# A change to a kernel

A Trainium2 kernel in Tile. Each change is traced through the code before it is run; then its result is given, and at the end why.

## The inputs

From the reference program:

~~~python
D_MODEL = 1024
BATCH = 1
SEQ = 1024
DEPTH = 1
N_MEM = 256
EPS = 1e-6
HEAD_DIM = 64
DIL_PATTERNS = ((128, 1), (512, 4), (2048, 16))
N_GROUPS = len(DIL_PATTERNS)
ATTN_SLOTS = 4
ATTN_HEADS = N_GROUPS * ATTN_SLOTS
ATTN_WIDTH = ATTN_HEADS * HEAD_DIM
ATTN_OUT = ATTN_SLOTS * HEAD_DIM
ROT_DIM = HEAD_DIM // 4
ROPE_THETA = 500000.0
CONV_WIDTH = 768
CONV_K = 3
MEM_HEADS = 4
MEM_HEAD_DIM = 128
MEM_WIDTH = MEM_HEADS * MEM_HEAD_DIM
N_BRANCH = 3
IN_SIZES = (ATTN_WIDTH, ATTN_WIDTH, ATTN_WIDTH, CONV_WIDTH, CONV_WIDTH, CONV_WIDTH,
            MEM_WIDTH, N_BRANCH * D_MODEL)
IN_COLS = sum(IN_SIZES)
IN_SPLITS = tuple(int(c) for c in np.cumsum(IN_SIZES)[:-1])
N_EXPERT_GROUPS = 4
EXPERTS_PER_GROUP = 8
N_EXPERTS = N_EXPERT_GROUPS * EXPERTS_PER_GROUP
TOP_K = 2
EXPERT_FF = 512
MOE_BLOCK = 256
kernel_name = 'hybrid_dilated_conv_mem_hmoe_block'
~~~

The reference program's inputs, by name, type and shape:

~~~text
x: float32 [1, 1024, 1024]
mem: float32 [1, 256, 1024]
positions: int32 [1, 1024]
g_mix: float32 [1, 1024]
g_mem: float32 [1, 1024]
w_in: float32 [1, 1024, 8192]
g_qn_attn: float32 [1, 64]
g_kn_attn: float32 [1, 64]
w_conv: float32 [1, 3, 768]
w_mem_kv: float32 [1, 1024, 1024]
g_qn_mem: float32 [1, 128]
g_kn_mem: float32 [1, 128]
w_proj_attn: float32 [1, 256, 1024]
w_proj_conv: float32 [1, 768, 1024]
w_proj_mem: float32 [1, 512, 1024]
w_out: float32 [1, 1024, 1024]
g_ffn: float32 [1, 1024]
w_router_group: float32 [1, 1024, 4]
b_router_group: float32 [1, 4]
w_router_expert: float32 [1, 1024, 32]
b_router_expert: float32 [1, 32]
w_gate: float32 [1, 32, 1024, 512]
w_up: float32 [1, 32, 1024, 512]
w_down: float32 [1, 32, 512, 1024]
~~~

## The kernel

This version passes the check below. Parts that the changes do not touch are left out, as marked.

~~~python
import math
from fractions import Fraction
from contextlib import ExitStack
import numpy as np
import concourse.bass as bass
import concourse.tile as tile
from concourse import mybir
from concourse.masks import make_identity
from concourse._compat import with_exitstack
F32 = mybir.dt.float32
F32R = mybir.dt.float32r
BF = mybir.dt.bfloat16
I32 = mybir.dt.int32
U32 = mybir.dt.uint32
AF = mybir.ActivationFunctionType
OP = mybir.AluOpType
AX = mybir.AxisListType
PSUM = bass.MemoryType.PSUM
DRAM = bass.MemoryType.DRAM
P = 128
S = 1024
D = 1024
NT = S // P
KT = D // P
# ... lines 25 to 32 left out
NE = 32
EFF = 512
CAP = 128
# ... lines 36 to 39 left out
class WStream:
    def __init__(self, nc, raw, hl, raw_bufs, hl_bufs):
        self.nc, self.raw, self.hl = nc, raw, hl
        self.raw_bufs, self.hl_bufs = raw_bufs, hl_bufs
        self.specs, self.raws, self.parts = [], {}, {}
        self.n_raw = self.n_split = self.n_done = 0
    def add(self, shape, loads):
        self.specs.append((shape, loads))
        return len(self.specs) - 1
# ... lines 49 to 52 left out
        t = self.raw.tile([P, 512], F32, name="wraw", tag="wraw")
        for lo, hi, sh, src in loads:
# ... lines 55 to 58 left out
        self.raws[i] = t[:, :n]
# ... lines 60 to 66 left out
        t = self.hl.tile([P, 2, 512], F32R, name="whl", tag="whl")
        self.nc.scalar.activation(t[:, 0, :n], r, AF.Copy)
        self.nc.vector.tensor_tensor(t[:, 1, :n], r, t[:, 0, :n].bitcast(F32), OP.subtract)
        self.parts[i] = t
# ... lines 71 to 76 left out
    def get(self, i):
        while self.n_split <= i:
            assert self.n_split < self.n_done + self.hl_bufs
            self._split()
        return self.parts[i]
    def done(self, i):
        assert i == self.n_done
        self.n_done += 1
        self.parts.pop(i)
        self.pump()
    def pump(self, k=1):
        while k > 0 and self.n_split < min(len(self.specs), self.n_done + self.hl_bufs):
            self._split()
            k -= 1
class Emit:
    def __init__(self):
        self.t = 0
        self.q = []
        self.hooks = []
    def later(self, n, fn):
        self.q.append((self.t + n, len(self.q), fn))
    def _due(self, all_=False):
        while True:
            for k, (t, _, fn) in enumerate(self.q):
                if all_ or t <= self.t:
                    self.q.pop(k)
# ... lines 103 to 112 left out
    def flush(self):
        while self.q:
# ... lines 115 to 117 left out
def tile_hybrid_block(ctx, tc, x, mem, positions, g_mix, g_mem, w_in, g_qn_attn, g_kn_attn,
                      w_conv, w_mem_kv, g_qn_mem, g_kn_mem, w_proj_attn, w_proj_conv,
                      w_proj_mem, w_out, g_ffn, w_rg, b_rg, w_re, b_re, w_gate, w_up, w_down,
                      out):
    nc = tc.nc
    ctx.enter_context(tc.manual_schedule())
# ... lines 124 to 128 left out
    w_gate, w_up, w_down = w_gate[0], w_up[0], w_down[0]
    const = ctx.enter_context(tc.tile_pool(name="const", bufs=1))
    small = ctx.enter_context(tc.tile_pool(name="small", bufs=3))
    bigA = ctx.enter_context(tc.tile_pool(name="bigA", bufs=4))
    bigB = ctx.enter_context(tc.tile_pool(name="bigB", bufs=4))
    r8 = ctx.enter_context(tc.tile_pool(name="r8", bufs=6))
    m8 = ctx.enter_context(tc.tile_pool(name="m8", bufs=2))
    mm = ctx.enter_context(tc.tile_pool(name="mm", bufs=4, space=PSUM))
    tr = ctx.enter_context(tc.tile_pool(name="tr", bufs=2, space=PSUM))
    sm = ctx.enter_context(tc.tile_pool(name="sm", bufs=2, space=PSUM))
    dram = ctx.enter_context(tc.tile_pool(name="dram", bufs=1, space=DRAM))
    stat_d = dram.tile([S, 3, 8], F32, name="stat_d")
    hbuf = dram.tile([S, D], F32, name="hbuf")
    ybuf = dram.tile([2 * S, D], F32, name="ybuf")
    kv_d = dram.tile([P, 2 * D], F32, name="kv_d")
    E = Emit()
    def a8(name, dt=F32):
        return bigA.tile([P, 2, 1024], dt, name=name, tag="a8")
# ... lines 147 to 150 left out
    def trb(name="trb"):
        return tr.tile([P, 512], F32, name=name, tag="tr")
    def smb(name="smb"):
        return sm.tile([P, 512], F32, name=name, tag="sm")
    def st(shape, name, dt=F32, bufs=None):
        return small.tile(shape, dt, name=name, tag=name, **({"bufs": bufs} if bufs else {}))
    def bc_rows(ap, n):
        return bass.AP(tensor=ap.tensor, offset=ap.offset, ap=[[0, P], [1, n]])
    def rsqrt(ss, n, inv_d):
        a = st([P, n], f"rq_a{n}")
        nc.vector.tensor_scalar(a, ss, inv_d, EPS, op0=OP.mult, op1=OP.add)
        y = st([P, n], f"rq_y{n}")
        nc.vector.tensor_scalar(y.bitcast(I32), a.bitcast(I32), -0.5, float(0x5F3759DF),
                                op0=OP.mult, op1=OP.add)
        t = st([P, n], f"rq_t{n}")
        for _ in range(3):
            nc.vector.scalar_tensor_tensor(t, y, -0.5, y, op0=OP.mult, op1=OP.mult)
            nc.vector.tensor_tensor(t, t, a, OP.mult)
            nc.vector.scalar_tensor_tensor(y, t, 1.5, y, op0=OP.add, op1=OP.mult)
        return y
    def mm3(ps, l, r, first, last):
        (lh, ll), (rh, rl) = l, r
        nc.tensor.matmul(ps, lhsT=lh, rhs=rh, start=first, stop=False)
        nc.tensor.matmul(ps, lhsT=lh, rhs=rl, start=False, stop=False)
        nc.tensor.matmul(ps, lhsT=ll, rhs=rh, start=False, stop=last)
    def split(hi, lo, src, g=None):
        if g is None:
            nc.scalar.activation(hi, src, AF.Copy)
            nc.vector.tensor_tensor(lo, src, hi.bitcast(F32), OP.subtract)
        else:
            nc.scalar.activation(hi, src, AF.Copy, scale=g)
            nc.vector.scalar_tensor_tensor(lo, src, g, hi.bitcast(F32), op0=OP.mult, op1=OP.subtract)
    ident = const.tile([P, P], F32, name="ident")
    make_identity(nc, ident)
    jp = const.tile([P, 256], F32, name="jp")
    nc.gpsimd.iota(jp, pattern=[[1, 256]], base=0, channel_multiplier=-1,
                   allow_small_or_imprecise_dtypes=True)
    wc = const.tile([P, 6, 3], F32, name="wc")
# ... lines 189 to 197 stand in the diff
    W = {}
    def plan_qkv(g):
        W["qk", g] = []
        for kt in range(KT):
            W["qk", g].append(ws.add([2, 256], [
                (0, 256, (256,), w_in_k[:, kt, C_Q + g * 256:C_Q + (g + 1) * 256]),
                (256, 512, (256,), w_in_k[:, kt, C_K + g * 256:C_K + (g + 1) * 256])]))
        W["v", g] = [blk(w_in_k, 2 * c, 2, C_V + g * 256, 256) for c in range(4)]
    def plan_proj(b, wp, nk):
        wpk = wp.rearrange("(k p) c -> p k c", p=P)
        W["proj", b] = []
# ... lines 209 to 212 left out
    def plan_conv():
        W["conv"] = []
        for j in range(6):
            W["conv"].append([ws.add([3, 128], [
                (0, 384, (3, 128),
                 w_in_k[:, kt, C_CONV:C_CONV + 2304].rearrange("p (s c) -> p s c", s=3)
                 [:, :, j * 128:(j + 1) * 128])]) for kt in range(KT)])
    def plan_wide(key, wk, c0):
        W[key] = [blk(wk, kt, 1, c0, 512) for kt in range(KT)]
# ... lines 222 to 239 left out
    hT = [r8.tile([P, 2, S], F32R, name=f"hT{k}", tag="r8") for k in range(6)]
    hT += [m8.tile([P, 2, S], F32R, name=f"hT{k}", tag="m8") for k in range(6, 8)]
    def hcols(kt, sl):
        return hT[kt][:, 0, sl], hT[kt][:, 1, sl]
    def head_norm(pool, ps, g_tile, bufs):
        sq = smb("sq")
        nc.scalar.activation(sq, ps, AF.Square)
        ss = st([P, 4], "ss4")
        nc.vector.tensor_reduce(ss, sq.rearrange("p (h d) -> p h d", d=MH), AX.X, OP.add)
        y = rsqrt(ss, 4, 1.0 / MH)
        qn = pool.tile([P, 4, MH], F32, name="mqn", tag="mqn", bufs=bufs)
        nc.vector.tensor_tensor(qn, ps.rearrange("p (h d) -> p h d", d=MH),
                                y[:, :, None].to_broadcast([P, 4, MH]), OP.mult)
        nc.gpsimd.tensor_tensor(qn, qn, g_tile[:, None, :].to_broadcast([P, 4, MH]), OP.mult)
        return qn
    def row_norm(rows, junk):
        n = len(rows)
        ss = st([P, n], f"ssr{n}")
        for i, r in enumerate(rows):
            nc.scalar.activation(junk, r, AF.Square, accum_out=ss[:, i:i + 1])
        y = rsqrt(ss, n, 1.0 / D)
        for i, r in enumerate(rows):
            nc.vector.tensor_scalar(r, r, y[:, i:i + 1], None, op0=OP.mult)
    xt = [a8("xt") for _ in range(4)]
# ... lines 264 to 269 left out
    ws.start()
    for i in range(4, NT):
        nc.gpsimd.dma_start(xrow[i], x[i * P:(i + 1) * P])
    gT = const.tile([P, 2, KT], F32, name="gT")
# ... lines 274 to 276 left out
    t0 = t0s.enter_context(tc.tile_pool(name="t0", bufs=1))
    junk = t0.tile([P, D], BF, name="junk")
# ... lines 279 to 282 left out
    memv = [m_.rearrange("p s (k m) -> p s k m", k=4) for m_ in memT]
# ... lines 284 to 286 left out
    for kp in range(4):
        p = trb()
        for b_ in range(2):
            for a in range(2):
                kt = 2 * kp + b_
                nc.tensor.transpose(p[:, (2 * b_ + a) * P:(2 * b_ + a + 1) * P],
                                    xm[:, a, kt * P:(kt + 1) * P], ident)
        for b_ in range(2):
            kt = 2 * kp + b_
            v_ = memv[kt // 4]
            split(v_[:, 0, kt % 4], v_[:, 1, kt % 4], p[:, b_ * 256:(b_ + 1) * 256],
                  gT[:, 1, kt:kt + 1])
    def mem_kv(key, m_):
        def u():
            ps = bank()
            for kt in range(KT):
                w = ws.get(W[key][kt])
                v_ = memv[kt // 4]
# ... lines 305 to 324 left out
        for kt in range(KT):
# ... lines 326 to 341 left out
    def rope_tables():
        with tc.tile_pool(name="rt", bufs=1) as rt:
# ... lines 344 to 353 left out
            def parts(unit, bits, n):
# ... lines 355 to 395 left out
    at = ExitStack()
# ... lines 397 to 402 left out
    nc.vector.tensor_scalar(mtmp, jp, 0.0, None, op0=OP.is_ge)
    nc.vector.scalar_tensor_tensor(maskI, jp, 128.0, mtmp, op0=OP.is_le, op1=OP.mult)
# ... lines 405 to 410 left out
    for m_ in (maskI, maskE, mask3):
# ... lines 412 to 416 left out
    def qk_chain(g, t, ps):
        dil = DILS[g]
        sq = smb("sq")
        nc.scalar.activation(sq, ps, AF.Square)
        ss = st([P, 8], "ss8")
# ... lines 422 to 437 left out
        def tp():
# ... lines 439 to 444 left out
            for c, dst in ((0, qT[g]), (1, kT[g])):
                for pr in range(2):
                    src = p[:, (2 * c + pr) * P:(2 * c + pr + 1) * P].rearrange(
# ... lines 448 to 477 left out
        for T in range(NT):
# ... lines 479 to 491 left out
    def softmax_unit(ps, nh, nk, mask, qt, h0, g):
        pt = atp.tile([P, 512], F32, name="pt", tag="pt", bufs=3)
        sg = statg[g]
        for h in range(nh):
            c = slice(h * nk, (h + 1) * nk)
            nc.vector.tensor_tensor_reduce(out=pt[:, c], in0=ps[h], in1=mask, scale=1.0,
                                           scalar=-3e38, op0=OP.add, op1=OP.max,
                                           accum_out=sg[:, qt, 0, h0 + h:h0 + h + 1])
        nb = st([P, 4], "nb")
        nc.vector.tensor_scalar(nb[:, :nh], sg[:, qt, 0, h0:h0 + nh], -0.125, None, op0=OP.mult)
        for h in range(nh):
            c = slice(h * nk, (h + 1) * nk)
            nc.scalar.activation(pt[:, c], pt[:, c], AF.Exp, bias=nb[:, h:h + 1], scale=0.125,
                                 accum_out=sg[:, qt, 1, h0 + h:h0 + h + 1])
# ... lines 506 to 648 left out
        nc.scalar.activation(ee, ee, AF.Exp, scale=0.125)
# ... lines 650 to 657 left out
        for hf in range(2):
# ... lines 659 to 679 left out
    def gate_mm(chunks, jj, o, last):
        pg = bank()
        for kt in range(KT):
# ... lines 683 to 690 left out
        for kt in range(nk):
# ... lines 692 to 700 left out
    def gate0(cb, jj, hf, o, last):
        if len(merged) <= cb:
            merged.append(a8("merged"))
        def u():
            pg = gate_mm(W["gate0"][cb], jj, o, last)
# ... lines 706 to 708 left out
    def proj0(cb, jj, hf, o, last):
        def u():
            pp = proj_mm([W["proj0"][cb]], 2, oT, jj, o, last)
            m_ = merged[cb][:, jj, o]
# ... lines 713 to 715 left out
    def project(b, nk, zT, tp_):
        for cb in range(4):
            gch, pch = W["proj", b][cb]
            for jj, hf, o, last in halves:
                def u(jj=jj, o=o, last=last):
                    pg = gate_mm(gch, jj, o, last)
# ... lines 722 to 724 left out
                    m_ = merged[cb][:, jj, o]
# ... lines 726 to 733 left out
    with tc.tile_pool(name="oT1p", bufs=1) as o1p:
        oT1 = o1p.tile([P, 2, S], F32R, name="oT1")
        with tc.tile_pool(name="ftp", bufs=1) as ftp:
# ... lines 737 to 745 left out
    with tc.tile_pool(name="zp", bufs=1) as zp:
        zT = [b8(f"zT{j}", F32R) for j in range(4)]
        zT += [zp.tile([P, 2, S], F32R, name=f"zT{j}", tag=f"zT{j}") for j in range(4, 6)]
        with tc.tile_pool(name="cvp", bufs=1) as cv:
# ... lines 750 to 752 left out
            for j in range(6):
                cxs = {}
                def cpart(s, hf, j=j):
                    ps = bank()
                    o = slice(hf * 512, (hf + 1) * 512)
                    for kt in range(KT):
                        w = ws.get(W["conv"][j][kt])
                        c = s * P
                        mm3(ps, (w[:, 0, c:c + P], w[:, 1, c:c + P]), hcols(kt, o),
                            kt == 0, kt == KT - 1)
                        if s == 1 and hf == 1:
                            ws.done(W["conv"][j][kt])
                    if s == 0:
                        cxs[hf] = cv.tile([P, 512], F32, name="cx", tag="cx", bufs=2)
                        nc.scalar.activation(cxs[hf], ps, AF.Copy)
                    elif s == 2:
                        nc.vector.tensor_tensor(up[:, 1 + hf * 512:1 + (hf + 1) * 512], ps, cxs[hf],
                                                OP.mult)
                    else:
                        y = cv.tile([P, 512], F32, name="yc", tag="cx", bufs=2)
                        nc.scalar.activation(y, up[:, hf * 512:hf * 512 + 512], AF.Copy,
                                             scale=wc[:, j, 0:1])
                        for kk in (1, 2):
                            nc.vector.scalar_tensor_tensor(y, up[:, hf * 512 + kk:hf * 512 + kk + 512],
# ... lines 777 to 779 left out
                        split(zT[j][:, 0, o], zT[j][:, 1, o], y)
                    ws.pump(2)
                for s in (0, 2, 1):
                    for hf in range(2):
                        E.unit(lambda s=s, hf=hf: cpart(s, hf))
        with tc.tile_pool(name="pjc", bufs=2) as pj:
            project(1, 6, zT, pj)
    mps = ExitStack()
    mp = mps.enter_context(tc.tile_pool(name="mp", bufs=1))
    kvs = mp.tile([P, 2 * D], F32, name="kvs")
    nc.gpsimd.dma_start(kvs, kv_d)
    kmT = kvs[:, 0:D].rearrange("p (h m) -> p h m", h=4)
    vm = kvs[:, D:2 * D].rearrange("p (k c) -> p k c", k=2)
    gqm = mp.tile([P, MH], F32, name="gqm")
    nc.gpsimd.dma_start(gqm, bc_rows(g_qn_mem, MH))
    mpt = mps.enter_context(tc.tile_pool(name="mpt", bufs=2))
    omT = [b8(f"omT{h}", F32R) for h in range(4)]
    mq, mP = {}, {}
    def mem_q(t):
        ps = bank()
        for kt in range(KT):
            w = ws.get(W["qm"][kt])
            mm3(ps, hcols(kt, slice(t * P, (t + 1) * P)), (w[:, 0], w[:, 1]), kt == 0, kt == KT - 1)
            if t == NT - 1:
                ws.done(W["qm"][kt])
        mq[t] = head_norm(mpt, ps, gqm, 2)
    def mem_s(t):
        qn = mq.pop(t)
        p = trb()
        for h in range(4):
            nc.tensor.transpose(p[:, h * P:(h + 1) * P], qn[:, h], ident)
        qm = mpt.tile([P, 4, P], F32, name="qm", tag="qm", bufs=1)
        nc.scalar.activation(qm, p.rearrange("p (h m) -> p h m", h=4), AF.Copy)
        for hp in range(2):
# ... lines 814 to 817 left out
            nb = st([P, 2], "mnb")
            nc.vector.tensor_reduce(nb, sps.rearrange("p (h m) -> p h m", h=2), AX.X, OP.max)
            nc.vector.tensor_scalar(nb, nb, -msc, None, op0=OP.mult)
            pt = mpt.tile([P, 512], F32, name="mpP", tag="mpP", bufs=3)
            dn = st([P, 2], "mdn")
            for h in range(2):
                nc.scalar.activation(pt[:, h * 256:(h + 1) * 256], sps[:, h * 256:(h + 1) * 256],
                                     AF.Exp, bias=nb[:, h:h + 1], scale=msc,
                                     accum_out=dn[:, h:h + 1])
            nc.vector.reciprocal(dn, dn)
            pv_ = pt.rearrange("p (h m) -> p h m", h=2)
            nc.gpsimd.tensor_tensor(pv_, pv_, dn[:, :, None].to_broadcast([P, 2, 256]), OP.mult)
            mP[t, hp] = pt
    def mem_pv(t):
        tok = slice(t * P, (t + 1) * P)
        for hp in range(2):
            pt = mP.pop((t, hp))
            p = trb()
            for c in range(4):
                nc.tensor.transpose(p[:, c * P:(c + 1) * P], pt[:, c * P:(c + 1) * P], ident)
            r_ = mpt.tile([P, 512], F32, name="mPT", tag="mPT", bufs=1)
            nc.scalar.activation(r_, p, AF.Copy)
            po = smb("po")
# ... lines 841 to 846 left out
            for h in range(2):
                o_ = omT[2 * hp + h]
                split(o_[:, 0, tok], o_[:, 1, tok], po[:, h * P:(h + 1) * P])
    for t in range(NT + 2):
        def u(t=t):
            if t < NT:
                mem_q(t)
            if 0 <= t - 2:
                mem_pv(t - 2)
            if 0 <= t - 1 < NT:
                mem_s(t - 1)
            ws.pump()
        E.unit(u)
    mps.close()
# ... lines 861 to 903 stand in the diff
            return self.parts[i]
        def done(self, i):
            assert i == self.n_done
            self.n_done += 1
# ... lines 908 to 937 stand in the diff
        nc.gpsimd.dma_start(gffn, bc_rows(g_ffn, D))
        def msplit(t):
            m_ = m8.tile([P, 2, KT, P], F32R, name="mt", tag="m8")
            for cb in range(4):
# ... lines 942 to 970 stand in the diff
        for hf in range(2):
            for t in range(NT):
                def u(t=t, hf=hf):
                    nxt = (hf, t + 1) if t + 1 < NT else (hf + 1, 0)
                    if nxt[0] < 2:
                        mts[nxt] = msplit(nxt[1])
                    xh = op_.tile([P, 512], F32, name="xh", tag="xh", bufs=2)
                    nc.gpsimd.dma_start(xh, x[t * P:(t + 1) * P, hf * 512:(hf + 1) * 512])
                    m_ = mts.pop((hf, t))
                    ps = bank()
                    for kt in range(KT):
                        w = ws.get(W["out", hf][kt])
                        mm3(ps, (m_[:, 0, kt], m_[:, 1, kt]), (w[:, 0], w[:, 1]),
                            kt == 0, kt == KT - 1)
                        if t == NT - 1:
# ... lines 986 to 1059 stand in the diff
        nc.tensor.matmul(ps[:, :256], lhsT=tri, rhs=M[:, 0].rearrange("p t e -> p (t e)"),
                         start=True, stop=False)
        for i in range(NT - 1):
            nc.tensor.matmul(rk[:, i + 1:], lhsT=ones,
                             rhs=M[:, 0, i][:, None, :].to_broadcast([P, NT - 1 - i, NE]),
                             start=False, stop=(i == NT - 2))
# ... lines 1066 to 1099 stand in the diff
        t1 = st([P, 8], "sl1")[:, :n]
        t2 = st([P, 8], "sl2")[:, :n]
# ... lines 1102 to 1112 stand in the diff
        T = lambda name, sh, dt=F32: op_.tile(sh, dt, name=name)
        cum = T("cum", [P, NE])
        cu2 = T("cu2", [P, NE])
        nc.vector.tensor_copy(cum, nx)
# ... lines 1117 to 1122 stand in the diff
        u_r = w_up.rearrange("e (p h a) f -> (e p h) (a f)", p=P, h=2)
        d_r = w_down.rearrange("e (p h a) d -> (e p h) (a d)", p=P, h=2)
        n_ovf = nc.values_load(toti[0:1, 0:1], min_val=0, max_val=15)
        with tc.For_i(0, n_ovf, 1):
            lt = T("o_lt", [P, NE])
            nc.vector.tensor_scalar(lt, cum, bt[:, 0:1], None, op0=OP.is_le)
            eb = T("o_eb", [P, 1])
            nc.vector.tensor_reduce(eb, lt, AX.X, OP.add)
            oh = T("o_oh", [P, NE])
            nc.vector.tensor_scalar(oh, iot[:, :NE], eb[:, 0:1], None, op0=OP.is_equal)
            nc.vector.tensor_tensor(lt, cum, nx, OP.subtract)
            nc.vector.tensor_tensor(lt, lt, oh, OP.mult)
            bs = T("o_bs", [P, 1])
            nc.vector.tensor_reduce(bs, lt, AX.X, OP.add)
            nc.vector.tensor_tensor(bs, bt, bs, OP.subtract)
            nc.vector.tensor_scalar(bs, bs, float(CAP), float(CAP), op0=OP.mult, op1=OP.add)
            pe_ = T("o_pe", [P, NT, NE])
            nc.vector.tensor_tensor(pe_, pos, oh[:, None, :].to_broadcast([P, NT, NE]), OP.mult)
            pc_ = T("o_pc", [P, NT])
            nc.vector.tensor_reduce(pc_, pe_, AX.X, OP.add)
            nc.vector.tensor_scalar(pc_, pc_, bs[:, 0:1], None, op0=OP.subtract)
            ps = smb("oslots")
            for i in range(NT):
                R = op_.tile([P, P], BF, name="o_R", tag="o_R", bufs=2)
                nc.vector.tensor_scalar(R, iob, pc_[:, i:i + 1], None, op0=OP.is_equal)
                nc.tensor.matmul(ps[:, 0:4], lhsT=R, rhs=aux[:, i], start=(i == 0), stop=(i == NT - 1))
            t1 = T("o_t1", [P, 1])
# ... lines 1150 to 1153 left out
            nc.vector.scalar_tensor_tensor(t1, sl[:, 1:2], float(P), t2, op0=OP.mult, op1=OP.add)
            nc.vector.tensor_tensor(t1, sl[:, 0:1], t1, OP.add)
            gi = T("o_gi", [P, 1], I32)
            nc.vector.tensor_copy(gi, t1)
            nc.vector.tensor_tensor(t2, sl[:, 3:4], eb, OP.not_equal)
            nc.vector.scalar_tensor_tensor(t1, t2, float(S), t1, op0=OP.mult, op1=OP.add)
            yi = T("o_yi", [P, 1], I32)
            nc.vector.tensor_copy(yi, t1)
            wi = T("o_wi", [P, 2], I32)
            wf = T("o_wf", [P, 1])
            nc.vector.scalar_tensor_tensor(wf, eb, float(P), pcol, op0=OP.mult, op1=OP.add)
# ... lines 1165 to 1182 stand in the diff
                    bounds_check=NE * P * 2 - 1, oob_is_err=False)
                return t.rearrange("p (a f) -> p a f", a=n)
            gu = []
            for src in (g_r, u_r):
                ps = bank()
                for h in range(2):
                    w = rows(src, h, 4)
                    for a in range(4):
                        nc.tensor.matmul(ps, lhsT=xT[:, 4 * h + a], rhs=w[:, a],
                                         start=(h == 0 and a == 0), stop=(h == 1 and a == 3))
                gu.append(ps)
            gs = T("o_gs", [P, EFF])
            nc.scalar.activation(gs, gu[0], AF.Silu)
            nc.vector.tensor_tensor(gs, gu[1], gs, OP.mult)
            p = trb()
            av = gs.rearrange("p (c a) -> p a c", a=4)
            for a in range(4):
                nc.tensor.transpose(p[:, a * P:(a + 1) * P], av[:, a], ident)
            aT = T("o_aT", [P, 4, P])
            nc.vector.tensor_copy(aT, p.rearrange("p (a c) -> p a c", a=4))
            py = [bank(), bank()]
            for h in range(2):
                w = rows(d_r, h, 2)
                for a in range(2):
                    for c in range(2):
                        nc.tensor.matmul(py[c], lhsT=aT[:, 2 * h + a], rhs=w[:, a, c * 512:(c + 1) * 512],
                                         start=(h == 0 and a == 0), stop=(h == 1 and a == 1))
            y = T("o_y", [P, D])
            for c in range(2):
                nc.vector.tensor_copy(y[:, c * 512:(c + 1) * 512], py[c])
            nc.gpsimd.indirect_dma_start(
                out=ybuf, out_offset=bass.IndirectOffsetOnAxis(ap=yi[:, 0:1], axis=0),
                in_=y, in_offset=None, bounds_check=2 * S - 1, oob_is_err=False)
            nc.vector.tensor_scalar(bt, bt, 1.0, None, op0=OP.add)
        ov.close()
    overflow()
# ... lines 1219 to 1229 stand in the diff
        for q in range(2):
            p = trb()
            for a in range(4):
                nc.tensor.transpose(p[:, a * P:(a + 1) * P], v[:, 4 * q + a], ident)
            pv = p.rearrange("p (a c) -> p a c", a=4)
            split(t[:, 0, 4 * q:4 * q + 4], t[:, 1, 4 * q:4 * q + 4], pv)
        XT[e] = t
    def proj_e(k, e):
        ps = bank()
        t = XT[e]
        for a in range(KT):
            ch = XW["gu"[k], e][a // 2]
            w = xs_.get(ch)
            c = slice((a % 2) * 512, (a % 2 + 1) * 512)
            mm3(ps, (t[:, 0, a], t[:, 1, a]), (w[:, 0, c], w[:, 1, c]), a == 0, a == KT - 1)
            if a % 2:
                xs_.done(ch)
        return ps
    def gate_e(e):
        ps = proj_e(0, e)
        G[e] = moe.tile([P, EFF], F32, name="gs", tag="gs")
        nc.scalar.activation(G[e], ps, AF.Silu)
    def up_e(e):
        ps = proj_e(1, e)
        ACT_[e] = moe.tile([P, EFF], F32, name="act", tag="act")
        nc.vector.tensor_tensor(ACT_[e], ps, G.pop(e), OP.mult)
        XT.pop(e)
    def actT_e(e):
        v = ACT_.pop(e).rearrange("p (c a) -> p a c", a=4)
# ... lines 1259 to 1288 stand in the diff
            actT_e(e - 1)
# ... lines 1290 to 1299 stand in the diff
    down_e(NE - 1)
    for t in range(NT):
        y2 = r8.tile([P, 2, D], F32, name="y2", tag="r8")
        nc.sync.dma_start(y2, ybuf.rearrange("(c t p) d -> t p c d", c=2, p=P)[t])
        o = x1[t // 2][:, t % 2]
        for c in range(2):
            nc.vector.scalar_tensor_tensor(o, y2[:, c], wts[:, c, t:t + 1], o, op0=OP.mult, op1=OP.add)
        nc.scalar.dma_start(out[t * P:(t + 1) * P], o)
_INS = ['x', 'mem', 'positions', 'g_mix', 'g_mem', 'w_in', 'g_qn_attn', 'g_kn_attn', 'w_conv',
        'w_mem_kv', 'g_qn_mem', 'g_kn_mem', 'w_proj_attn', 'w_proj_conv', 'w_proj_mem', 'w_out',
        'g_ffn', 'w_router_group', 'b_router_group', 'w_router_expert', 'b_router_expert',
        'w_gate', 'w_up', 'w_down']
_OUTS = [((1, S, D), 'float32')]
def kernel(**inputs):
# ... lines 1314 to 1318 left out
    for name in _INS:
        a = np.ascontiguousarray(inputs[name])
        arrays[f"in_{name}_dram"] = a
        args.append(nc.dram_tensor(f"in_{name}_dram", a.shape, mybir.dt.from_np(a.dtype),
                                   kind="ExternalInput").ap())
    for i, (shape, dtype) in enumerate(_OUTS):
        dt = mybir.dt.from_np(np.dtype(dtype))
        args.append(nc.dram_tensor(f"out_{i}_dram", shape, dt, kind="ExternalOutput").ap())
# ... lines 1327 to 1330 left out
~~~

## The check

Each version is built for the chip and then run in the instruction-level simulator with its race detector on. The run must end, and the outputs must be finite and agree with the reference within bounds. A version can fail by a data race, a semaphore race, a deadlock, NaN or inf, wrong values, a read of memory that it has not written, or a refusal by the build. The simulator fills memory that was never written with NaN and refuses most reads of bytes that still belong to an earlier tile. Tile gives a tile its slot at its first write; tiles of one tag take their slots in the order in which the code first writes them, while other ready work may be reordered; a deadlock over slots is found when the kernel is built.

## Change 1, to the kernel above

~~~diff
--- before.py
+++ after.py
@@ -189,9 +189,9 @@
     for kk in range(3):
         nc.gpsimd.dma_start(wc[:, :, kk], w_conv[0, kk].rearrange("(j p) -> p j", p=P))
     dense = ExitStack()
-    wraw = dense.enter_context(tc.tile_pool(name="wrawp", bufs=6))
+    wraw = dense.enter_context(tc.tile_pool(name="wrawp", bufs=5))
     whl = dense.enter_context(tc.tile_pool(name="whlp", bufs=8))
-    ws = WStream(nc, wraw, whl, 6, 8)
+    ws = WStream(nc, wraw, whl, 5, 8)
     w_in_k = w_in.rearrange("(k p) c -> p k c", p=P)
     def blk(wk, k0, nk, c0, ncol):
         return ws.add([nk, ncol], [(0, nk * ncol, (nk, ncol), wk[:, k0:k0 + nk, c0:c0 + ncol])])
@@ -861,43 +861,48 @@
     with tc.tile_pool(name="pjm", bufs=2) as pj:
         project(2, 4, omT, pj)
     post = ctx.enter_context(tc.tile_pool(name="post", bufs=1, side="right"))
-    gu_v = [w.rearrange("e (p a) f -> e p a f", a=8) for w in (w_gate, w_up)]
-    dn_v = w_down.rearrange("e (p a) d -> e p a d", a=4)
+    gu_v = [w.rearrange("e (p a) f -> e p (a f)", a=8) for w in (w_gate, w_up)]
+    dn_v = w_down.rearrange("e (p a) d -> e p (a d)", a=4)
     class XStream:
-        def __init__(self):
-            self.specs, self.raws, self.parts = [], {}, {}
-            self.n_raw = self.n_split = self.n_done = 0
+        def __init__(self, ahead, bufs):
+            self.n_ahead, self.bufs = ahead, bufs
+            self.specs, self.raws, self.chunks, self.parts = [], {}, [], {}
+            self.n_raw = self.n_rel = self.n_split = self.n_done = 0
         def add(self, kind, src):
             self.specs.append((kind, src))
             i = len(self.specs) - 1
-            return [2 * i, 2 * i + 1]
+            if kind == "dn":
+                return i
+            self.chunks += [(i, 0), (i, 1)]
+            return [len(self.chunks) - 2, len(self.chunks) - 1]
         def load(self):
             kind, src = self.specs[self.n_raw]
-            if kind == "gu":
-                t = r8.tile([P, 2, 1024], F32, name="xw", tag="r8")
-            else:
-                t = bigA.tile([P, 2, 1024], F32, name="xw", tag="a8")
-            nc.sync.dma_start(t.rearrange("p a f -> p (a f)"), src.rearrange("p a f -> p (a f)"))
+            pool, tag = (r8, "r8") if kind == "gu" else (bigA, "a8")
+            t = pool.tile([P, 2, 1024], F32, name="xw", tag=tag)
+            nc.sync.dma_start(t.rearrange("p a f -> p (a f)"), src)
             self.raws[self.n_raw] = t
             self.n_raw += 1
+        def ahead(self):
+            while self.n_raw < min(len(self.specs), self.n_rel + self.n_ahead):
+                self.load()
+        def piece(self, i):
+            while self.n_raw <= i:
+                self.load()
+            return self.raws[i]
+        def release(self, i):
+            self.raws.pop(i)
+            self.n_rel += 1
+            self.ahead()
         def split(self):
-            i = self.n_split
-            r, h = divmod(i, 2)
-            while self.n_raw <= r:
-                self.load()
-            src = self.raws[r][:, h]
+            r, h = self.chunks[self.n_split]
+            src = self.piece(r)[:, h]
             t = c8.tile([P, 2, 1024], F32R, name="xhl", tag="xhl")
             nc.scalar.activation(t[:, 0], src, AF.Copy)
             nc.vector.tensor_tensor(t[:, 1], src, t[:, 0].bitcast(F32), OP.subtract)
+            self.parts[self.n_split] = t
+            self.n_split += 1
             if h == 1:
-                self.raws.pop(r)
-            self.parts[i] = t
-            self.n_split += 1
-            self.ahead()
-        def ahead(self):
-            while (self.n_raw < len(self.specs)
-                   and self.n_raw < self.n_split // 2 + XRAW):
-                self.load()
+                self.release(r)
         def get(self, i):
             while self.n_split <= i:
                 self.split()
@@ -908,30 +913,33 @@
             self.parts.pop(i)
             self.pump()
         def pump(self):
-            if self.n_split < min(2 * len(self.specs), self.n_done + XHL):
+            if self.n_split < min(len(self.chunks), self.n_done + self.bufs):
                 self.split()
-    XRAW, XHL = 8, 5
-    xs_ = XStream()
+    XHL = 5
+    xs_ = XStream(10, XHL)
     XW = {}
     def plan_gu(k, e):
-        XW["gu"[k], e] = sum([xs_.add("gu", gu_v[k][e][:, 4 * i:4 * i + 4]) for i in range(2)], [])
+        XW["gu"[k], e] = sum([xs_.add("gu", gu_v[k][e][:, i * 2048:(i + 1) * 2048])
+                              for i in range(2)], [])
     def plan_dn(e):
-        XW["d", e] = sum([xs_.add("dn", dn_v[e][:, 2 * i:2 * i + 2]) for i in range(2)], [])
+        XW["d", e] = [xs_.add("dn", dn_v[e][:, i * 2048:(i + 1) * 2048]) for i in range(2)]
     for e in range(NE):
         plan_gu(0, e)
         if e:
             plan_dn(e - 1)
         plan_gu(1, e)
     plan_dn(NE - 1)
-    for _ in range(6):
-        xs_.load()
     wr = post.tile([P, KT, 36], F32, name="wr")
     nc.gpsimd.dma_start(wr[:, :, 0:4], w_rg[0].rearrange("(k p) c -> p k c", p=P))
     nc.gpsimd.dma_start(wr[:, :, 4:36], w_re[0].rearrange("(k p) c -> p k c", p=P))
+    gfT = post.tile([P, KT], F32, name="gfT")
+    nc.gpsimd.dma_start(gfT, g_ffn[0].rearrange("(k p) -> p k", p=P))
+    nc.gpsimd.tensor_tensor(wr, wr, gfT[:, :, None].to_broadcast([P, KT, 36]), OP.mult)
     br = post.tile([P, 36], F32, name="br")
     nc.gpsimd.dma_start(br[:, 0:4], bc_rows(b_rg, 4))
     nc.gpsimd.dma_start(br[:, 4:36], bc_rows(b_re, 32))
     lg = post.tile([P, NT, 36], F32, name="lg")
+    ssx = post.tile([P, NT, 2], F32, name="ssx")
     x1 = [b8("x1") for _ in range(4)]
     with tc.tile_pool(name="op", bufs=1) as op_:
         gffn = op_.tile([P, D], F32, name="gffn")
@@ -942,29 +950,38 @@
                 c = slice(2 * cb, 2 * cb + 2)
                 split(m_[:, 0, c], m_[:, 1, c], merged[cb][:, :, t * P:(t + 1) * P])
             return m_
-        def tail(t):
+        def tail(t, hf):
             xr = x1[t // 2][:, t % 2]
-            h2 = op_.tile([P, D], F32, name="h2", tag="h2")
-            ss = st([P, 1], "ss1")
-            nc.scalar.activation(h2, xr, AF.Square, accum_out=ss)
-            y = rsqrt(ss, 1, 1.0 / D)
-            nc.vector.scalar_tensor_tensor(h2, xr, y[:, 0:1], gffn, op0=OP.mult, op1=OP.mult)
-            nc.gpsimd.dma_start(hbuf[t * P:(t + 1) * P], h2)
+            o = slice(hf * 512, (hf + 1) * 512)
+            sq = smb("sq")
+            nc.scalar.activation(sq, xr[:, o], AF.Square, accum_out=ssx[:, t, hf:hf + 1])
+            y = None
+            if hf == 1:
+                ss = st([P, 1], "ss1")
+                nc.vector.tensor_tensor(ss, ssx[:, t, 0:1], ssx[:, t, 1:2], OP.add)
+                y = rsqrt(ss, 1, 1.0 / D)
+                h2 = op_.tile([P, D], F32, name="h2", tag="h2", bufs=2)
+                nc.scalar.activation(h2, xr, AF.Copy, scale=y[:, 0:1])
+                nc.gpsimd.tensor_tensor(h2, h2, gffn, OP.mult)
+                nc.gpsimd.dma_start(hbuf[t * P:(t + 1) * P], h2)
             def tp():
-                h2T = op_.tile([P, KT, P], F32, name="h2T", tag="h2T")
-                for q in range(2):
-                    p = trb()
-                    for a in range(4):
-                        nc.tensor.transpose(p[:, a * P:(a + 1) * P],
-                                            h2[:, (4 * q + a) * P:(4 * q + a + 1) * P], ident)
-                    nc.scalar.activation(h2T[:, 4 * q:4 * q + 4], p.rearrange("p (a c) -> p a c", a=4),
-                                         AF.Copy)
+                xT = op_.tile([P, 512], F32, name="x1T", tag="x1T")
+                p = trb()
+                for a in range(4):
+                    nc.tensor.transpose(p[:, a * P:(a + 1) * P],
+                                        xr[:, hf * 512 + a * P:hf * 512 + (a + 1) * P], ident)
+                nc.scalar.activation(xT, p, AF.Copy)
                 def lgt():
                     ps = smb("lgp")
-                    for kt in range(KT):
-                        nc.tensor.matmul(ps[:, :36], lhsT=h2T[:, kt], rhs=wr[:, kt],
-                                         start=(kt == 0), stop=(kt == KT - 1))
-                    nc.vector.tensor_tensor(lg[:, t], ps[:, :36], br, OP.add)
+                    for a in range(4):
+                        nc.tensor.matmul(ps[:, :36], lhsT=xT[:, a * P:(a + 1) * P],
+                                         rhs=wr[:, 4 * hf + a], start=(a == 0), stop=(a == 3))
+                    if hf == 0:
+                        nc.vector.tensor_copy(lg[:, t], ps[:, :36])
+                    else:
+                        nc.vector.tensor_tensor(lg[:, t], ps[:, :36], lg[:, t], OP.add)
+                        nc.vector.scalar_tensor_tensor(lg[:, t], lg[:, t], y[:, 0:1], br,
+                                                       op0=OP.mult, op1=OP.add)
                 E.later(1, lgt)
             E.later(1, tp)
         mts = {(0, 0): msplit(0)}
@@ -986,74 +1003,77 @@
                             ws.done(W["out", hf][kt])
                     nc.vector.tensor_tensor(x1[t // 2][:, t % 2, hf * 512:(hf + 1) * 512], ps, xh,
                                             OP.add)
-                    if hf == 1:
-                        tail(t)
-                    ws.pump(1)
+                    tail(t, hf)
+                    ws.pump()
+                    if (hf, t) == (0, 1):
+                        for _ in range(6):
+                            xs_.load()
                 E.unit(u)
+        while xs_.n_raw < 8:
+            xs_.load()
         E.flush()
     dense.close()
     post2 = ctx.enter_context(tc.tile_pool(name="post2", bufs=1, side="right"))
-    iot = post.tile([P, P], F32, name="iot")
+    iot = post2.tile([P, P], F32, name="iot")
     nc.gpsimd.iota(iot, pattern=[[1, P]], base=0, channel_multiplier=0,
                    allow_small_or_imprecise_dtypes=True)
-    iob = post.tile([P, P], BF, name="iob")
-    nc.vector.tensor_copy(iob, iot)
-    tri = post.tile([P, P], BF, name="tri")
-    nc.vector.tensor_scalar(tri, jp[:, :P], 0.0, None, op0=OP.is_gt)
-    ones = post.tile([P, P], BF, name="ones")
-    nc.vector.memset(ones, 1.0)
-    pcol = post.tile([P, 1], F32, name="pcol")
-    nc.vector.tensor_scalar(pcol, jp[:, 0:1], -1.0, None, op0=OP.mult)
-    aux = post.tile([P, NT, 4], BF, name="aux")
-    nc.vector.tensor_copy(aux[:, :, 0], pcol.to_broadcast([P, NT]))
-    nc.vector.tensor_copy(aux[:, :, 1], iot[:, :NT])
-    nc.vector.memset(aux[:, :, 2], 1.0)
+    iob = post2.tile([P, P], BF, name="iob")
+    nc.gpsimd.tensor_copy(iob, iot)
+    tri = post2.tile([P, P], BF, name="tri")
+    nc.gpsimd.tensor_scalar(tri, jp[:, :P], 0.0, None, op0=OP.is_gt)
+    ones = post2.tile([P, P], BF, name="ones")
+    nc.gpsimd.memset(ones, 1.0)
+    pcol = post2.tile([P, 1], F32, name="pcol")
+    nc.gpsimd.tensor_scalar(pcol, jp[:, 0:1], -1.0, None, op0=OP.mult)
+    aux = post2.tile([P, NT, 4], BF, name="aux")
+    nc.gpsimd.tensor_copy(aux[:, :, 0], pcol.to_broadcast([P, NT]))
+    nc.gpsimd.tensor_copy(aux[:, :, 1], iot[:, :NT])
+    nc.gpsimd.memset(aux[:, :, 2], 1.0)
     xe = [post2.tile([P, D], F32, name=f"xe{i}") for i in range(2)]
     for t_ in xe:
         nc.gpsimd.memset(t_, 0.0)
-    wts = post.tile([P, 2, NT], F32, name="wts")
-    pos = post.tile([P, NT, NE], F32, name="pos")
-    nx = post.tile([P, NE], F32, name="nx")
-    toti = post.tile([P, 1], I32, name="toti")
-    def routing():
+    wts = post2.tile([P, 2, NT], F32, name="wts")
+    pos = post2.tile([P, NT, NE], F32, name="pos")
+    nx = post2.tile([P, NE], F32, name="nx")
+    toti = post2.tile([P, 1], I32, name="toti")
+    idx = post2.tile([P, NE], I32, name="idx")
+    yrow = post2.tile([P, NE], I32, name="yrow")
+    def routing(rp):
         T = lambda name, sh, dt=F32: rp.tile(sh, dt, name=name)
+        b4 = [P, NT, 4]
         gmx = T("gmx", [P, NT])
         nc.vector.tensor_reduce(gmx, lg[:, :, 0:4], AX.X, OP.max)
-        gd = T("gd", [P, NT, 4])
-        nc.vector.tensor_tensor(gd, lg[:, :, 0:4], gmx[:, :, None].to_broadcast([P, NT, 4]), OP.subtract)
-        ge = T("ge", [P, NT, 4])
+        gd = T("gd", b4)
+        nc.vector.tensor_tensor(gd, lg[:, :, 0:4], gmx[:, :, None].to_broadcast(b4), OP.subtract)
+        ge = T("ge", b4)
         nc.scalar.activation(ge, gd, AF.Exp)
-        pg = T("pg", [P, NT])
-        nc.vector.tensor_reduce(pg, ge, AX.X, OP.add)
-        nc.vector.reciprocal(pg, pg)
-        oh = T("oh", [P, NT, 4])
+        oh = T("oh", b4)
         nc.vector.tensor_scalar(oh, gd, 0.0, None, op0=OP.is_ge)
-        free = T("free", [P, NT])
-        nc.vector.tensor_scalar(free, oh[:, :, 0], -1.0, 1.0, op0=OP.mult, op1=OP.add)
+        seen = T("seen", [P, NT])
         for g in range(1, 4):
-            nc.vector.tensor_tensor(oh[:, :, g], oh[:, :, g], free, OP.mult)
+            prev = oh[:, :, 0] if g == 1 else seen
+            nc.vector.tensor_tensor(oh[:, :, g], oh[:, :, g], prev, OP.is_gt)
             if g < 3:
-                nc.vector.tensor_tensor(free, free, oh[:, :, g], OP.subtract)
-        pen = T("pen", [P, NT, 4])
+                nc.vector.tensor_tensor(seen, prev, oh[:, :, g], OP.max)
+        pen = T("pen", b4)
         nc.vector.tensor_scalar(pen, oh, -1.0, -NEG, op0=OP.add, op1=OP.mult)
-        em = T("em", [P, NT, NE])
-        for t in range(NT):
-            v_ = em[:, t].rearrange("p (g e) -> p g e", g=4)
-            s_ = lg[:, t, 4:36].rearrange("p (g e) -> p g e", g=4)
-            nc.vector.tensor_tensor(v_, s_, oh[:, t][:, :, None].to_broadcast([P, 4, 8]), OP.mult)
-            nc.vector.tensor_tensor(v_, v_, pen[:, t][:, :, None].to_broadcast([P, 4, 8]), OP.add)
+        em = T("em", [P, NT, 4, 8])
+        b48 = [P, NT, 4, 8]
+        nc.vector.tensor_tensor(em, lg[:, :, 4:36].rearrange("p t (g e) -> p t g e", g=4),
+                                oh[:, :, :, None].to_broadcast(b48), OP.mult)
+        nc.vector.tensor_tensor(em, em, pen[:, :, :, None].to_broadcast(b48), OP.add)
         m8_ = T("m8v", [P, NT, 8])
         i8 = T("i8", [P, NT, 8], U32)
         for t in range(NT):
-            nc.vector.max(m8_[:, t], em[:, t])
-            nc.vector.max_index(i8[:, t], m8_[:, t], em[:, t])
+            et = em[:, t].rearrange("p g e -> p (g e)")
+            nc.vector.max(m8_[:, t], et)
+            nc.vector.max_index(i8[:, t], m8_[:, t], et)
         idf = T("idf", [P, NT, 2])
         nc.vector.tensor_copy(idf, i8[:, :, 0:2])
-        nc.vector.tensor_copy(aux[:, :, 3], idf[:, :, 0])
         M = T("Mh", [P, 2, NT, NE], BF)
         for c in range(2):
-            for t in range(NT):
-                nc.vector.tensor_scalar(M[:, c, t], iot[:, :NE], idf[:, t, c:c + 1], None, op0=OP.is_equal)
+            nc.vector.tensor_tensor(M[:, c], iot[:, None, :NE].to_broadcast([P, NT, NE]),
+                                    idf[:, :, c][:, :, None].to_broadcast([P, NT, NE]), OP.is_equal)
         nc.vector.tensor_tensor(M[:, 0], M[:, 0], M[:, 1], OP.add)
         ps = smb("rank")
         rk = ps[:, :256].rearrange("p (t e) -> p t e", e=NE)
@@ -1066,34 +1086,36 @@
         pc = smb("count")
         for i in range(NT):
             nc.tensor.matmul(pc[:, :NE], lhsT=ones, rhs=M[:, 0, i], start=(i == 0), stop=(i == NT - 1))
-        nc.vector.memset(nx, 0.0)
-        for m_ in range(1, S // CAP):
-            nc.vector.scalar_tensor_tensor(nx, pc[:, :NE], float(CAP * m_), nx, op0=OP.is_gt, op1=OP.add)
-        tot = T("tot", [P, 1])
-        nc.vector.tensor_reduce(tot, nx, AX.X, OP.add)
-        nc.vector.tensor_copy(toti, tot)
+        nc.vector.tensor_copy(aux[:, :, 3], idf[:, :, 0])
         nc.vector.scalar_tensor_tensor(pos, rk, 1.0, M[:, 0], op0=OP.add, op1=OP.mult)
         nc.vector.tensor_scalar(pos, pos, -1.0, None, op0=OP.add)
-        e2 = T("e2", [P, NT])
-        nc.vector.tensor_tensor(e2, m8_[:, :, 1], m8_[:, :, 0], OP.subtract)
-        nc.scalar.activation(e2, e2, AF.Exp)
-        rs = T("rs", [P, NT])
-        nc.vector.tensor_scalar(rs, e2, 1.0, None, op0=OP.add)
-        nc.vector.reciprocal(rs, rs)
-        nc.vector.tensor_tensor(wts[:, 0], pg, rs, OP.mult)
-        nc.vector.tensor_tensor(wts[:, 1], wts[:, 0], e2, OP.mult)
-    with tc.tile_pool(name="rp", bufs=1) as rp:
-        routing()
-    idx = post.tile([P, NE], I32, name="idx")
-    yrow = post.tile([P, NE], I32, name="yrow")
-    def slots(e0, n):
+        def rest():
+            nc.vector.memset(nx, 0.0)
+            for m_ in range(1, S // CAP):
+                nc.vector.scalar_tensor_tensor(nx, pc[:, :NE], float(CAP * m_), nx, op0=OP.is_gt,
+                                               op1=OP.add)
+            tot = T("tot", [P, 1])
+            nc.vector.tensor_reduce(tot, nx, AX.X, OP.add)
+            nc.vector.tensor_copy(toti, tot)
+            pg = T("pg", [P, NT])
+            nc.vector.tensor_reduce(pg, ge, AX.X, OP.add)
+            nc.vector.reciprocal(pg, pg)
+            e2 = T("e2", [P, NT])
+            nc.vector.tensor_tensor(e2, m8_[:, :, 1], m8_[:, :, 0], OP.subtract)
+            nc.scalar.activation(e2, e2, AF.Exp)
+            rs = T("rs", [P, NT])
+            nc.vector.tensor_scalar(rs, e2, 1.0, None, op0=OP.add)
+            nc.vector.reciprocal(rs, rs)
+            nc.vector.tensor_tensor(wts[:, 0], pg, rs, OP.mult)
+            nc.vector.tensor_tensor(wts[:, 1], wts[:, 0], e2, OP.mult)
+        return rest
+    def slots(pool, e0, n, engs):
         ps = smb("slots")
         for e in range(e0, e0 + n):
             o = (e - e0) * 4
             for i in range(NT):
-                R = moe.tile([P, P], BF, name="R", tag="R", bufs=4)
-                eng = nc.vector if i % 2 else nc.gpsimd
-                eng.tensor_scalar(R, iob, pos[:, i, e:e + 1], None, op0=OP.is_equal)
+                R = pool.tile([P, P], BF, name="R", tag="R", bufs=4)
+                engs[i % len(engs)].tensor_scalar(R, iob, pos[:, i, e:e + 1], None, op0=OP.is_equal)
                 nc.tensor.matmul(ps[:, o:o + 4], lhsT=R, rhs=aux[:, i], start=(i == 0),
                                  stop=(i == NT - 1))
         v = ps[:, :4 * n].rearrange("p (e c) -> p e c", c=4)
@@ -1102,11 +1124,22 @@
         es = slice(e0, e0 + n)
         nc.vector.tensor_scalar(t2, v[:, :, 2], -BIG, BIG, op0=OP.mult, op1=OP.add)
         nc.vector.scalar_tensor_tensor(t1, v[:, :, 1], float(P), t2, op0=OP.mult, op1=OP.add)
-        nc.vector.tensor_tensor(t1, v[:, :, 0], t1, OP.add)
-        nc.vector.tensor_copy(idx[:, es], t1)
+        nc.vector.tensor_tensor(idx[:, es], v[:, :, 0], t1, OP.add)
         nc.vector.tensor_tensor(t2, v[:, :, 3], iot[:, es], OP.not_equal)
         nc.vector.scalar_tensor_tensor(t1, t2, float(S), t1, op0=OP.mult, op1=OP.add)
-        nc.vector.tensor_copy(yrow[:, es], t1)
+        nc.vector.tensor_tensor(yrow[:, es], v[:, :, 0], t1, OP.add)
+    def gather(e):
+        nc.gpsimd.indirect_dma_start(
+            out=xe[e % 2], out_offset=None, in_=hbuf,
+            in_offset=bass.IndirectOffsetOnAxis(ap=idx[:, e:e + 1], axis=0),
+            bounds_check=S - 1, oob_is_err=False)
+    with tc.tile_pool(name="rp", bufs=1) as rp:
+        rest = routing(rp)
+        slots(rp, 0, 1, (nc.vector, nc.vector, nc.gpsimd))
+        gather(0)
+        rest()
+        slots(rp, 1, 1, (nc.vector, nc.gpsimd))
+        gather(1)
     def overflow():
         ov = ExitStack()
         op_ = ov.enter_context(tc.tile_pool(name="ovf", bufs=1))
@@ -1117,6 +1150,8 @@
         for k_ in (1, 2, 4, 8, 16):
             nc.vector.tensor_copy(cu2, cum)
             nc.vector.tensor_tensor(cum[:, k_:], cu2[:, k_:], cu2[:, :NE - k_], OP.add)
+        xo = T("o_xe", [P, D])
+        nc.gpsimd.memset(xo, 0.0)
         bt = T("bt", [P, 1])
         nc.vector.memset(bt, 0.0)
         g_r = w_gate.rearrange("e (p h a) f -> (e p h) (a f)", p=P, h=2)
@@ -1165,18 +1200,18 @@
             for h in range(2):
                 nc.vector.tensor_scalar(wi[:, h:h + 1], wf, 2.0, float(h), op0=OP.mult, op1=OP.add)
             nc.gpsimd.indirect_dma_start(
-                out=xe[0], out_offset=None, in_=hbuf,
+                out=xo, out_offset=None, in_=hbuf,
                 in_offset=bass.IndirectOffsetOnAxis(ap=gi[:, 0:1], axis=0),
                 bounds_check=S - 1, oob_is_err=False)
             xT = T("o_xT", [P, KT, P])
-            v = xe[0].rearrange("p (c a) -> p a c", a=KT)
+            v = xo.rearrange("p (c a) -> p a c", a=KT)
             for q in range(2):
                 p = trb()
                 for a in range(4):
                     nc.tensor.transpose(p[:, a * P:(a + 1) * P], v[:, 4 * q + a], ident)
                 nc.vector.tensor_copy(xT[:, 4 * q:4 * q + 4], p.rearrange("p (a c) -> p a c", a=4))
             def rows(src, h, n):
-                t = op_.tile([P, 2048], F32, name="o_w", tag="o_w", bufs=2)
+                t = m8.tile([P, 2048], F32, name="o_w", tag="m8")
                 nc.gpsimd.indirect_dma_start(
                     out=t, out_offset=None, in_=src,
                     in_offset=bass.IndirectOffsetOnAxis(ap=wi[:, h:h + 1], axis=0),
@@ -1219,11 +1254,6 @@
     c8 = ctx.enter_context(tc.tile_pool(name="c8", bufs=XHL))
     moe = ctx.enter_context(tc.tile_pool(name="moe", bufs=1))
     XT, G, ACT_, AT = {}, {}, {}, {}
-    def gather(e):
-        nc.gpsimd.indirect_dma_start(
-            out=xe[e % 2], out_offset=None, in_=hbuf,
-            in_offset=bass.IndirectOffsetOnAxis(ap=idx[:, e:e + 1], axis=0),
-            bounds_check=S - 1, oob_is_err=False)
     def xeT(e):
         v = xe[e % 2].rearrange("p (c a) -> p a c", a=KT)
         t = m8.tile([P, 2, KT, P], F32R, name="xT", tag="m8")
@@ -1259,30 +1289,27 @@
         p = trb()
         for a in range(4):
             nc.tensor.transpose(p[:, a * P:(a + 1) * P], v[:, a], ident)
-        t = moe.tile([P, 2, 4, P], F32R, name="aT", tag="aT")
-        split(t[:, 0], t[:, 1], p.rearrange("p (a c) -> p a c", a=4))
+        t = moe.tile([P, 4, P], F32, name="aT", tag="aT")
+        nc.scalar.activation(t, p.rearrange("p (a c) -> p a c", a=4), AF.Copy)
         AT[e] = t
     def down_e(e):
         t = AT.pop(e)
         ps = [bank(), bank()]
-        for a in range(4):
-            ch = XW["d", e][a]
-            w = xs_.get(ch)
-            for h in range(2):
-                c = slice(h * 512, (h + 1) * 512)
-                mm3(ps[h], (t[:, 0, a], t[:, 1, a]), (w[:, 0, c], w[:, 1, c]), a == 0, a == 3)
-            xs_.done(ch)
-        y = moe.tile([P, D], F32, name="ye", tag="ye")
+        for i in range(2):
+            pc_ = XW["d", e][i]
+            w = xs_.piece(pc_)
+            for a in range(2):
+                for h in range(2):
+                    nc.tensor.matmul(ps[h], lhsT=t[:, 2 * i + a], rhs=w[:, a, h * 512:(h + 1) * 512],
+                                     start=(i == 0 and a == 0), stop=(i == 1 and a == 1))
+            xs_.release(pc_)
+        y = moe.tile([P, D], F32, name="ye", tag="ye", bufs=2)
         for h in range(2):
             nc.scalar.activation(y[:, h * 512:(h + 1) * 512], ps[h], AF.Copy)
         nc.gpsimd.indirect_dma_start(
             out=ybuf, out_offset=bass.IndirectOffsetOnAxis(ap=yrow[:, e:e + 1], axis=0),
             in_=y, in_offset=None, bounds_check=2 * S - 1, oob_is_err=False)
-    slots(0, 2)
-    gather(0)
-    gather(1)
     xeT(0)
-    nxt_slot = 2
     for e in range(NE):
         gate_e(e)
         if e:
@@ -1290,10 +1317,8 @@
             down_e(e - 1)
         if e + 1 < NE:
             xeT(e + 1)
-        if nxt_slot < NE and nxt_slot <= e + 4:
-            slots(nxt_slot, 2)
-            nxt_slot += 2
         if e + 2 < NE:
+            slots(moe, e + 2, 1, (nc.gpsimd, nc.vector))
             gather(e + 2)
         up_e(e)
     actT_e(NE - 1)
~~~

### Trace

1. Hunks in order.
- `wrawp` and `WStream` go from 6 to 5 raw buffers.
- `XStream` is rewritten. "gu" pieces (tag r8) are split by chunk; "dn" pieces (tag a8) are read raw. The window is 10 and is counted by releases.
- `gfT` scales `wr`; `ssx` is new.
- `tail(t, hf)` now runs on each half, with `sq` in the `sm` PSUM pool, `x1T` of 2 KiB and `h2` with bufs=2.
- Prefetch moves to unit (0,1) and to after the units.
- Constants move to `post2`, and several are now made by gpsimd.
- `routing` is batched and returns `rest`; `slots` takes a pool; gathers 0 and 1 precede `overflow`.
- `overflow` gets `xo`, and `o_w` takes tag m8.
- `aT` becomes plain F32, `ye` gets bufs=2, and `down_e` uses fp32 matmuls.

2. Space while dense is open: `wraw` loses 2 KiB. `op_` goes from gffn 4 + h2 4 + h2T 4 + xh 4 = 16 KiB to 4 + 8 + 2 + 4 = 18 KiB. `post` gains 96 bytes but gives its tables to `post2`, opened after `dense.close()`. No net growth.

3. Space in the expert loop, in bytes: bigA 32768, bigB 32768, r8 49152 and m8 16384 make 131072. c8 at 5 × 8192 gives 172032. moe has gs 2048, act 2048, aT 2048, ye 8192, R 1024, giving 187392. post2 is about 11072, giving 198464; post about 2560, giving 201024; visible const about 1700, giving about 202720. The `small` tags are mostly 96 bytes each, so about two dozen add about 2600. The Trainium skill's SBUF page puts the usable size near 208 KiB, 212992 bytes. The visible total stays about 7 KiB below that; left-out const lines are not counted.

4. Stream indices. Specs run g0 = 0,1; u0 = 2,3; g1 = 4,5; d0 = 6,7; u1 = 8,9; g2 = 10,11; d1 = 12,13. A gu add appends two chunks, so `XW["g",0]` is [0,1,2,3], and `a // 2` picks the right one. Piece i holds rows a = 4i..4i+3, and half h holds two of them. For dn, piece i holds a = 2i and 2i+1, matching `t[:, 2 * i + a]` and `w[:, a, h * 512:...]`. The transposed `v` orders f as c*4+a, the layout of "(p a) d". Indices agree.

5. Can 10 pieces over-fill the tags? Six are loaded at (0,1), all r8; then 6 and 7 (a8). The split of chunk 1 releases piece 0, so n_rel = 1 and loads 8, 9, 10 are emitted. Load 8 takes piece 0's slot. Load 9 is the eighth r8 tile and must wait for piece 1, whose second split (chunk 3) is emitted later. Load 10 waits for piece 2.

6. Does that close a cycle? These loads sit on the sync queue. Splitting piece 1 needs only load 1, an xhl slot out of 5, and ACT/DVE work before it. That work consumes pieces 0 and 1, so nothing before the split needs load 9 or later. Middle trip: a gu load waits for the gu piece six earlier. `done` splits one chunk ahead, so work up to that split uses only lower piece numbers. A dn load for e waits for dn of e-2, consumed after gate(e-1); that needs nothing past u(e-1), which precedes d(e) in the spec order. Last trip: specs end at piece 191, and `min(len(self.specs), ...)` stops `ahead`. The wait is on a later instruction, but of another queue and with no return edge.

7. Could the early loads block the `out` weights? The six r8 loads replace hT0–5, whose last readers are the gate matmuls of `project(2, ...)`, emitted earlier. Loads 6 and 7 replace `merged`; the last `msplit`, for (1,7), is emitted in unit (1,6), before `while xs_.n_raw < 8`. Neither depends on later weights.

8. `tail`. `sq` is write-only; ACT writes F32 in one 2 KiB bank, legal by the PSUM page, and the wanted sums go to `ssx`. Both columns of `ssx[:, t]` are written before the hf=1 add. Does `y` outlive its tile? `rq_y1` has 3 slots. `tp` comes at most one unit later and `lgt` at most one after that, so at most y of t, t+1 and t+2 live together: three fit. `Emit.unit` is left out, but the printed delays are 1 and 1.

9. Logits. `xr` columns hf*512+a*128 pair with `wr[:, 4 * hf + a]`. `gfT` uses "(k p) -> p k", the layout of `wr`. The hf=0 sum is copied to `lg`; hf=1 adds, then multiplies by y and adds `br`. That is rstd·Σx·g·w + b, the old formula. The add has one PSUM input. `x1T` has one buffer, but PE's transposes for the next unit do not depend on the ACT copy, so `lgt` can still free it.

10. Routing. With oh1 > oh0, then `seen` = max, the first maximum stays, as `free` did. `em` operands have three free dims: lg strides 36, 8, 1 and oh strides 4, 1, 0. Three fit the 3-D patterns. M compares iot with idf by broadcast; both are written. `aux[:, :, 3]` is written before `slots(rp, 0, ...)`.

11. PSUM `sm` has two slots: rank, count, then "slots". Rank is freed by `pos`, which precedes slots(0). Count stays live into `rest`; slots(1) comes after `rest`, so DVE frees count before PE needs it. No block.

12. Slot arithmetic: t1 no longer holds v0, and both `idx` and `yrow` add `v[:, :, 0]` at the end. One operand is PSUM, the other SBUF. Columns 0 and 1 are made in rp and e+2 = 2..31 in the loop, each before its gather and `down_e`. `gather(e + 2)` rewrites xe[e%2] after `xeT(e)` read it.

13. Overflow: `xo` is zeroed first, so skipped rows are defined, and xe[0], already gathered, is not overwritten. `o_w` is 8 KiB in an 8 KiB m8 slot; six per trip rotate over two slots, with mt already dead. Gpsimd's new table builders touch only SBUF, as the GPSIMD page requires.

14. Weighing: no wrong index, unwritten read or illegal operand appears. The riskiest new access is the r8 load issued beyond six slots; it closes because `self.release(r)` follows a split that needs only earlier pieces. What remains is the builder refusing that wait, or a tighter space total in unseen lines. The forecast is that the version passes.

Verdict before the run: it passes the check (chance of passing: 79 in 100).

### Result

The version passed the check.

## Why change 1 passed

A near version deadlocked:

~~~text
DeadlockException: Deadlock detected!
Tile xw_9772 (needed by I-9773, InstDMACopy from kernel.py::882) is waiting for a slot of tag 'r8' of pool 'r8' (bufs=6); all of that tag's slots are held by xw_8827, xw_8829, xw_8831, xw_8833, xw_8835, xw_8837.
If the tiles on a line above must be live at the same time, raise bufs= for their tag or give some of them another tag.
  line 1351, in kernel: with _tile.TileContext(nc) as tc:
~~~

From that version to this one:

~~~diff
--- before.py
+++ after.py
@@ -1010,5 +1010,6 @@
                             xs_.load()
                 E.unit(u)
-        xs_.ahead()
+        while xs_.n_raw < 8:
+            xs_.load()
         E.flush()
     dense.close()
~~~

The easiest place to break is the prefetch ahead of the expert loop. `while xs_.n_raw < 8: xs_.load()` stops at eight pieces. Pieces 0 to 5 are "gu" and fill the six `r8` slots. Pieces 6 and 7 are "dn" and take tag `a8`, whose `merged` tiles have their last reader in an `msplit` emitted earlier. No load in that stretch waits for a split.

The near version called `xs_.ahead()` there. With `n_rel` 0 and `n_ahead` 10 its limit is ten, so it also emits pieces 8 and 9, both "gu". The message fits: an `xw` load waits for `r8` while six `xw` tiles hold all six slots. Those slots are freed by `split`, first reached from `gate_e(0)`, which comes after `overflow()` and its `tc.For_i`.

A load that waits for a later split is not fatal by itself. In this version the release of piece 0 emits loads 8, 9 and 10, and 9 needs piece 1's slot, whose second split comes later. The difference is likely the loop standing between load and split. The message does not name the loop. The rule about slots comes from the message and the code.

On a chip. No chip run of this version is shown, and a pass in the simulator leaves that open.

The trace in hindsight. The pass was reached, but by only part of the cause. Steps 5 and 6 decided it, correctly tracing loads 8, 9 and 10 after the first release. Step 7 looked at `while xs_.n_raw < 8` only for the `out` weights and the readers of the tiles that the loads replace, and no step asked what a larger count would meet before `overflow()`. Step 14 credits `self.release(r)` alone; the stop at eight matters as much. 

The result settles for the checker the space total of step 3 and the slot waits of steps 5, 6 and 11. Step 3 left uncounted const lines open, and step 8 rested on the left-out `Emit.unit`.

To carry over. When a prefetch window is counted by releases, count the loads of each tag emitted before the first release can be reached, and check what, such as a `tc.For_i`, stands between them and that release.
